# A change to a kernel

A Trainium2 kernel in Tile for eight cores. Each change is traced through the code before it is run; then its result is given, and at the end why.

## The inputs

From the reference program:

~~~python
D_MODEL = 2048
BATCH = 1
SEQ = 512
DEPTH = 1
PLE_DIM = 256
MIX_WIDTH = D_MODEL
LRU_WIDTH = MIX_WIDTH // 2
LRU_BLOCKS = 16
LRU_BLOCK_DIM = LRU_WIDTH // LRU_BLOCKS
CONV_WIDTH = 4
LRU_C = 8.0
HEAD_DIM = 64
N_HEADS = (MIX_WIDTH - LRU_WIDTH) // HEAD_DIM
N_KV = 4
HEADS_PER_KV = N_HEADS // N_KV
KV_W = N_KV * HEAD_DIM
CMP_LEN = 32
CMP_STRIDE = 16
CMP_HIDDEN = 256
SEL_BLOCK = 64
N_SELECT = 16
N_LOCAL_FORCED = 2
WINDOW = 512
Q_BLOCK = 128
SEL_Q_CHUNK = 32
N_BUCKETS = 32
MAX_DISTANCE = 128
D_FF = 4 * D_MODEL
NORM_EPS = 1e-6
NEG_INF = -1e30
FORCE_SCORE = 1e4
IN_SIZES = (LRU_WIDTH, LRU_WIDTH, N_HEADS * HEAD_DIM, KV_W, KV_W, KV_W, KV_W, KV_W, KV_W, 3 * N_HEADS)
IN_DIM = sum(IN_SIZES)
SPLIT_POINTS = tuple(int(v) for v in np.cumsum(IN_SIZES)[:-1])
kernel_name = "hymba_rglru_nsa_hybrid_layer"
~~~

The reference program's inputs, by name, type and shape, before any split over the cores:

~~~text
x: bfloat16 [1, 512, 2048]
p: bfloat16 [1, 1, 512, 256]
norm_mix_pre: bfloat16 [1, 2048]
norm_mix_post: bfloat16 [1, 2048]
norm_mlp_pre: bfloat16 [1, 2048]
norm_mlp_post: bfloat16 [1, 2048]
w_in: bfloat16 [1, 2048, 4656]
conv_w: bfloat16 [1, 4, 1024]
conv_b: bfloat16 [1, 1024]
lru_wa: bfloat16 [1, 16, 64, 64]
lru_ba: bfloat16 [1, 16, 64]
lru_wx: bfloat16 [1, 16, 64, 64]
lru_bx: bfloat16 [1, 16, 64]
lru_lambda: bfloat16 [1, 1024]
cmp_pe_k: bfloat16 [1, 32, 64]
cmp_w1_k: bfloat16 [1, 2048, 256]
cmp_w2_k: bfloat16 [1, 256, 64]
cmp_pe_v: bfloat16 [1, 32, 64]
cmp_w1_v: bfloat16 [1, 2048, 256]
cmp_w2_v: bfloat16 [1, 256, 64]
rel_bias: bfloat16 [32, 16]
gnorm_lru: bfloat16 [1, 1024]
gnorm_nsa: bfloat16 [1, 1024]
w_out: bfloat16 [1, 2048, 2048]
mlp_w1: bfloat16 [1, 2048, 8192]
mlp_w2: bfloat16 [1, 8192, 2048]
ple_gate: bfloat16 [1, 2048, 2048]
ple_proj: bfloat16 [1, 256, 2048]
~~~

## The kernel

This version passes the check below.

~~~python
import math
import numpy as np
import ml_dtypes
import concourse.bass as bass
import concourse.tile as tile
from concourse.libnrt import PhysicalAddress, get_dma_mask_from_physical, logical_to_physical_core_id
from concourse import mybir
BF = mybir.dt.bfloat16
I32 = mybir.dt.int32
ET = mybir.EngineType
F32 = mybir.dt.float32
ALU = mybir.AluOpType
AF = mybir.ActivationFunctionType
AX = mybir.AxisListType
S = 512
D = 2048
KT = 16
NB = 32
EPS = 1e-6
NEG = -1e30
GC = 0.7978845608028654
RADIX = 16
NREV = 992
def input_shard_spec():
    c8 = ("core_a", "core_b", "hbm")
    return {
        "norm_mix_post": (None, c8),
        "norm_mlp_pre": (None, c8),
        "norm_mlp_post": (None, c8),
        "conv_w": (None, None, c8),
        "conv_b": (None, c8),
        "lru_wa": (None, c8, None, None),
        "lru_ba": (None, c8, None),
        "lru_wx": (None, c8, None, None),
        "lru_bx": (None, c8, None),
        "lru_lambda": (None, c8),
        "rel_bias": (None, c8),
        "gnorm_lru": (None, c8),
        "gnorm_nsa": (None, c8),
        "w_out": (None, None, c8),
        "mlp_w1": (None, None, c8),
        "mlp_w2": (None, None, c8),
        "ple_gate": (None, None, c8),
        "ple_proj": (None, None, c8),
    }
def _bucket(n):
    if n < 16:
        return n
    v = 16 + int(math.log(n / 16.0) / math.log(8.0) * 16)
    return min(v, 31)
def _onehot_col(dist):
    col = np.zeros(33, np.float32)
    if dist < 0:
        col[32] = 1.0
        return col
    b = _bucket(dist)
    col[b] += 1.0
    col[31] -= 1.0
    return col
def _consts():
    a = np.zeros((33, 383), np.float32)
    for j in range(383):
        a[:, j] = _onehot_col(480 - (225 + j))
    b = np.zeros((33, NREV), np.float32)
    for i in range(NREV):
        res, quo = i % 16, i // 16
        b[:, res * 62 + quo] = _onehot_col(480 - i)
    oh = np.concatenate([a, b], 1).astype(ml_dtypes.bfloat16)
    m = np.zeros((128, 3, 128), np.float32)
    for i in range(128):
        m[i, 0, i] = 1.0
        m[i, 1, 127 - i] = 1.0
        m[i, 2, (i + 64) % 128] = 1.0
    f = np.zeros((128, 2), np.float32)
    f[:, 0] = (np.arange(128) >= 31)
    return oh, m.reshape(128, 384).astype(ml_dtypes.bfloat16), f
def kernel(tc, ins, outs):
    nc = tc.nc
    V, A, G, T_, SP = nc.vector, nc.scalar, nc.gpsimd, nc.tensor, nc.sync
    out = outs[0][0]
    pid = SP.partition_id()
    grp = SP.snap(pid // 2)
    par = SP.snap(pid % 2)
    vgrp = V.snap(V.partition_id() // 2)
    oh_np, m_np, f_np = _consts()
    oh_d = nc.inline_tensor(oh_np, name="c_onehot")
    m_d = nc.inline_tensor(m_np, name="c_perms")
    f_d = nc.inline_tensor(f_np, name="c_f32")
    NV = 383 + NREV
    vec_d = nc.dram_tensor("vec_scratch", [2, NV], BF)
    from contextlib import ExitStack
    es = ExitStack()
    with es:
        def pool(name, bufs=1):
            return es.enter_context(tc.sbuf_pool(name=name, bufs=bufs))
        cst = pool("cst")
        R1, R2, R3, R4, R5, R6 = (pool(f"R{i}") for i in range(1, 7))
        wk = pool("wk")
        rot = pool("rot", 2)
        psA = es.enter_context(tc.psum_pool(name="psA", bufs=2))
        psS = es.enter_context(tc.psum_pool(name="psS", bufs=4))
        psO = es.enter_context(tc.psum_pool(name="psO", bufs=2))
        es.enter_context(tc.manual_schedule(engines={ET.PE, ET.Activation, ET.DVE, ET.Pool, ET.SP}))
        def mm(shape, name="mm"):
            return psA.tile(shape, F32, tag="mm", name=name)
        def after(dma, ins):
            tc.add_manual_dep(dma.ins, ins.ins.name,
                              mybir.DependencyInfo(mybir.DependencyClass.Sync, mybir.DependencyReason.DATA),
                              reason="load order")
        xst = [R1.tile([128, 4, 512], BF, offset=4096 * i, name=f"xst{i}") for i in range(4)]
        xT = [R1.tile([128, 4, S], BF, offset=16384 + 4096 * i, name=f"xT{i}") for i in range(4)]
        wu = [R2.tile([128, 8, 128], BF, offset=2048 * i, name=f"wu{i}") for i in range(2)]
        wgz = [R2.tile([128, 8, 128], BF, offset=4096 + 2048 * i, name=f"wgz{i}") for i in range(2)]
        cols = [("a", 256, 128), ("q", 384, 128), ("v", 640, 134)]
        wz = {}
        for nm, o, w in cols:
            wz[nm] = R2.tile([128, KT, w], BF, offset=o * KT * 2, name="wz_" + nm)
        cw1 = R2.tile([128, 32, 256], BF, offset=24832, name="cw1")
        oh = R3.tile([33, NV], BF, offset=0, name="oh")
        vrow = R3.tile([2, NV], BF, offset=2752, name="vrow")
        pst = cst.tile([128, 4, 256], BF, name="pst")
        wout = R6.tile([128, KT, 256], BF, offset=0, name="wout")
        wproj = cst.tile([128, 2, 256], BF, name="wproj")
        yl = R5.tile([128, 8, S], BF, offset=0, name="yl")
        yn = [R5.tile([128, 8, 256], BF, offset=8192 + 4096 * i, name=f"yn{i}") for i in range(2)]
        perm = cst.tile([128, 3, 128], BF, name="perm")
        ident, jrev, pswap = perm[:, 0, :], perm[:, 1, :], perm[:, 2, :]
        cf = cst.tile([128, 2], F32, name="cf")
        ones_f = cst.tile([128, 128], BF, name="ones_f")
        ones_b = cst.tile([128, 1], BF, name="ones_b")
        vst = cst.tile([32, 128], BF, name="vst")
        tab = cst.tile([33, 2], BF, name="tab")
        wab = cst.tile([128, 2, 128], BF, name="wab")
        qz = wk.tile([128, 4, S], BF, name="qz")
        vst0 = cst.tile([16, 128], BF, name="vst0")
        vst1 = cst.tile([3, 128], BF, name="vst1")
        hn = cst.tile([128, 4], F32, name="hn")
        vtok = wk.tile([128, 2, 4, 65], BF, name="vtok")
        V.memset(vtok[:], 1.0)
        vcs = wk.tile([32, 65], BF, name="vcs")
        V.memset(vcs[:], 1.0)
        V.memset(tab[32:33, :], NEG)
        V.memset(vst[:], 0.0)
        V.memset(wab[:], 0.0)
        V.memset(ones_f[:], 1.0)
        V.memset(ones_b[:], 1.0)
        up = wk.tile([128, S + 3], F32, name="up")
        V.memset(up[:, 0:3], 0.0)
        kcT = wk.tile([128, 31], BF, name="kcT")
        V.memset(kcT[:], 0.0)
        sel = cst.tile([128, 2, 32], BF, name="sel")
        kS = wk.tile([128, S], BF, name="kS")
        kW = wk.tile([128, S], BF, name="kW")
        xv = ins["x"][0].rearrange("(t p) c -> p t c", p=128)
        win = ins["w_in"][0].rearrange("(k p) c -> p k c", p=128)
        inflight = []
        def ld(out_, in_, us, dep=None):
            d = SP.dma_start(out=out_, in_=in_)
            tot = 0.0
            for prev, u in reversed(inflight):
                if tot >= 2.5:
                    after(d, prev)
                    break
                tot += u
            inflight.append((d, us))
            if dep is not None:
                after(d, dep)
            return d
        def ldw(nm, dst0, col, w):
            ld(wz[nm][:, :, dst0:dst0 + w], win[:, :, bass.ds(col, w)], 2.9 if w == 128 else 1.4)
        wabst = cst.tile([128, 2, 64], BF, name="wabst")
        pest = cst.tile([32, 128], BF, name="pest")
        SP.dma_start(out=perm[:].rearrange("p a b -> p (a b)"), in_=m_d[:, :])
        SP.dma_start(out=vst0[:, :], in_=ins["norm_mix_pre"][0].rearrange("(a b) -> a b", b=128))
        SP.dma_start(out=xst[0][:], in_=xv[:, :, 0:512])
        SP.dma_start(out=vst[0:4, :], in_=ins["conv_w"][0])
        SP.dma_start(out=wu[0][:], in_=win[:, 0:8, bass.ds(pid * 128, 128)])
        SP.dma_start(out=xst[1][:], in_=xv[:, :, 512:1024])
        SP.dma_start(out=tab[0:32, :], in_=ins["rel_bias"][:, :])
        ld(xst[2][:], xv[:, :, 1024:1536], 1.6)
        ld(wgz[0][:], win[:, 0:8, bass.ds(pid * 128 + 1024, 128)], 1.4)
        ld(xst[3][:], xv[:, :, 1536:2048], 1.6)
        ld(oh[:], oh_d[:, :], 0.3)
        ld(wu[1][:], win[:, 8:16, bass.ds(pid * 128, 128)], 1.4)
        ld(wgz[1][:], win[:, 8:16, bass.ds(pid * 128 + 1024, 128)], 1.4)
        G.dma_start(out=vst[4:5, :], in_=ins["conv_b"][:, :])
        G.dma_start(out=vst[7:8, :], in_=ins["lru_lambda"][:, :])
        G.dma_start(out=vst[5:6, :], in_=ins["lru_ba"][0].rearrange("(o a) b -> o (a b)", o=1))
        G.dma_start(out=vst[6:7, :], in_=ins["lru_bx"][0].rearrange("(o a) b -> o (a b)", o=1))
        for j, nm in enumerate(("lru_wa", "lru_wx")):
            G.dma_start(out=wabst[:, j, :], in_=ins[nm][0].rearrange("b i j -> (b i) j"))
        G.dma_start(out=vst[8:9, :], in_=ins["gnorm_lru"][:, :])
        G.dma_start(out=pest[:, 0:64], in_=ins["cmp_pe_v"][0])
        G.dma_start(out=pest[:, 64:128], in_=ins["cmp_pe_k"][0])
        G.dma_start(out=vst1[0:1, :], in_=ins["gnorm_nsa"][:, :])
        G.dma_start(out=vst1[1:3, :], in_=ins["norm_mlp_pre"][0].rearrange("(a b) -> a b", b=128))
        G.dma_start(out=cf[:], in_=f_d[:, :])
        G.memset(qz[:], 0.0)
        G.memset(kS[64:128], 0.0)
        G.memset(kW[0:64], 0.0)
        for k_, r in ((kS, 64), (kS, 96), (kW, 0), (kW, 32)):
            G.memset(k_[r:r + 1], 1.0)
        G.memset(hn[:], -0.5)
        c16 = cst.tile([128, 1], F32, name="c16")
        G.memset(c16[:], 0.0625)
        G.tensor_copy(sel[:], ident[:, 0:2].unsqueeze(2).to_broadcast([128, 2, 32]))
        ldw("a", 0, grp * 64 + 3584 - par * 256, 64)
        ldw("a", 64, grp * 64 + 3072 + par * 1024, 64)
        ldw("q", 0, pid * 128 + 2048, 128)
        ldw("v", 0, grp * 64 + 3840, 64)
        ldw("v", 64, grp * 64 + 4352, 64)
        ldw("v", 128, pid * 6 + 4608, 6)
        for m in range(2):
            for j, nm in enumerate(("cmp_w1_v", "cmp_w1_k")):
                ld(cw1[j * 64:(j + 1) * 64, m * 16:(m + 1) * 16, :],
                   ins[nm][0].rearrange("(l d) h -> d l h", d=64)[:, m * 16:(m + 1) * 16], 1.6)
        cw2 = cst.tile([128, 2, 2, 64], BF, name="cw2")
        ld(cw2[:, 0], ins["cmp_w2_k"][0].rearrange("(m p) d -> p m d", p=128), 0.2)
        ld(cw2[:, 1], ins["cmp_w2_v"][0].rearrange("(m p) d -> p m d", p=128), 0.2)
        base = vec_d[:, :]
        def dram_ap(off, dims):
            return bass.AP(tensor=base.tensor, offset=off, ap=dims)
        bz = cst.tile([128, 2, 256], BF, name="bz")
        bc = cst.tile([128, 2, 56], BF, name="bc")
        gpre = cst.tile([128, 16], F32, name="gpre")
        pt = psS.tile([128, 8, 128], BF, tag="s", name="tpv")
        T_.transpose(pt[:, 0, 0:16], vst0[:, :], ident[0:16, 0:16])
        V.tensor_copy(gpre[:], pt[:, 0, 0:16])
        def bias_rows():
            o = 0
            while o < NV:
                n = min(512, NV - o)
                pv = psS.tile([128, S], F32, tag="s", name="pv")
                T_.matmul(pv[0:2, 0:n], tab[:], oh[:, o:o + n], start=True, stop=True)
                A.copy(vrow[:, o:o + n], pv[0:2, 0:n])
                o += n
        ssx = cst.tile([128, 16], F32, name="ssx")
        def u_mm(c, ps, w):
            for kk in range(4):
                k = c * 4 + kk
                T_.matmul(ps[:], w[k // 8][:, k % 8, :], xT[c][:, kk, :], start=(k == 0), stop=(k == KT - 1))
        vec = cst.tile([128, 16], F32, name="vec")
        peT = cst.tile([128, 32], BF, name="peT")
        cvw, cvb = vec[:, 0:4], vec[:, 4:5]
        gl, gn, gmlp = vec[:, 8:9], vec[:, 9:10], vec[:, 10:12]
        lv = cst.tile([128, 8], F32, name="lv")
        bah, bxh, c1h, c1 = lv[:, 0:1], lv[:, 1:2], lv[:, 2:3], lv[:, 3:4]
        def small_vectors():
            pt = psS.tile([128, 8, 128], BF, tag="s", name="tpv2")
            T_.transpose(pt[:, 0, 0:32], vst[:, :], ident[0:32, 0:32])
            V.tensor_copy(vec[:, 0:9], pt[:, 0, 0:9])
            V.tensor_scalar(out=lv[:, 4:5], in0=vec[:, 7:8], scalar1=-1.0, scalar2=None, op0=ALU.mult)
            V.tensor_scalar(out=lv[:, 0:2], in0=vec[:, 5:7], scalar1=0.5, scalar2=None, op0=ALU.mult)
            V.tensor_tensor(out=lv[:, 5:6], in0=lv[:, 4:5], in1=vec[:, 7:8], op=ALU.min)
            for j in range(2):
                for b in range(2):
                    V.tensor_copy(wab[b * 64:(b + 1) * 64, j, b * 64:(b + 1) * 64], wabst[b * 64:(b + 1) * 64, j, :])
        def rstd(dst, src, n, nm):
            sh = list(src.shape)
            v = rot.tile(sh, F32, tag="nv", name=nm + "_v")
            V.tensor_scalar(out=v[:], in0=src, scalar1=1.0 / n, scalar2=EPS, op0=ALU.mult, op1=ALU.add)
            G.tensor_tensor(out=dst, in0=v[:], in1=hn[:, 0:sh[1]], op=ALU.pow)
        def x_stats(c):
            for t in range(4):
                junk = rot.tile([128, 512], BF, tag="junk2", name="junk")
                acc = ssx[:, t * 4 + c:t * 4 + c + 1]
                if t == 3 and c < 3:
                    V.scalar_tensor_tensor(out=junk[:], in0=xst[c][:, t, :], scalar=1.0, in1=xst[c][:, t, :],
                                           op0=ALU.mult, op1=ALU.mult, accum_out=acc)
                else:
                    A.activation(junk[:], xst[c][:, t, :], AF.Square, accum_out=acc)
        def x_trans(c):
            for kk in range(4):
                k = c * 4 + kk
                pt = psS.tile([128, 8, 128], BF, tag="s", name="tpx")
                for t in range(4):
                    T_.transpose(pt[:, t, :], xst[c][:, t, kk * 128:(kk + 1) * 128], ident)
                V.tensor_scalar(out=xT[c][:, kk, :], in0=pt[:, 0:4].rearrange("p a b -> p (a b)"),
                                scalar1=gpre[:, k:k + 1], scalar2=None, op0=ALU.mult)
        s4 = cst.tile([128, 4], F32, name="s4")
        rx = cst.tile([128, 4], F32, name="rx")
        dg = wk.tile([128, 2, 4, 128], BF, name="dg")
        rxp = wk.tile([128, 4], BF, name="rxp")
        rxd = wk.tile([128, 2, 4], F32, name="rxd")
        Rx = cst.tile([128, S], F32, name="Rx")
        wflat = vtok[:].rearrange("p a b c -> p (a b c)")
        pg = mm([128, S], "pg")
        for _ in range(5):
            T_.matmul(pg[:], wflat[:, 0:128], wflat[:, 0:S], start=True, stop=True)
        x_trans(0); x_stats(0)
        pu = mm([128, S], "pu")
        u_mm(0, pu, wu)
        for _ in range(2):
            T_.matmul(pg[:], wflat[:, 0:128], wflat[:, 0:S], start=True, stop=True)
        x_trans(1); x_stats(1)
        u_mm(1, pu, wu)
        x_trans(2); x_stats(2)
        u_mm(0, pg, wgz)
        x_trans(3); x_stats(3)
        V.reduce_sum(s4[:], ssx[:].rearrange("p (t c) -> p t c", t=4), axis=AX.X)
        rstd(rx[:], s4[:], D, "rx")
        u_mm(1, pg, wgz)
        small_vectors()
        A.activation(lv[:, 6:7], lv[:, 5:6], AF.Exp)
        A.activation(lv[:, 7:8], lv[:, 6:7], AF.Ln, bias=1.0)
        bias_rows()
        G.dma_start(out=vec_d[:, :], in_=vrow[:])
        V.tensor_copy(rxp[:], rx[:])
        V.tensor_copy(rxd[:, 0], rxp[:])
        V.tensor_tensor(out=rxd[:, 1], in0=rx[:], in1=rxd[:, 0], op=ALU.subtract)
        for t in range(4):
            for r in range(2):
                V.tensor_scalar(out=dg[:, r, t, :], in0=ident, scalar1=rxd[:, r, t:t + 1], scalar2=None, op0=ALU.mult)
        u_mm(2, pu, wu); u_mm(2, pg, wgz)
        pr = psS.tile([128, S], F32, tag="s", name="pr")
        for r in range(2):
            T_.matmul(pr[:], ones_f[:], dg[:, r].rearrange("p a b -> p (a b)"), start=(r == 0), stop=(r == 1))
        A.copy(Rx[:], pr[:])
        u_mm(3, pu, wu); u_mm(3, pg, wgz)
        def zmm(nm, name, spare=False, ps=None, ks=range(KT)):
            if ps is None:
                ps = psS.tile([128, S], F32, tag="s", name=name) if spare else mm([128, S], name)
            for k in ks:
                T_.matmul(ps[:], wz[nm][:, k, :], xT[k // 4][:, k % 4, :], start=(k == 0), stop=(k == KT - 1))
            return ps
        groups = [list(range(8))]
        def gather(cc, sem, dst, src, pat):
            inc = cc.remote_dma_broadcast_einops(dst, src, remote_sem=sem, repeat=pat)
            cc.wait_inc(sem, inc, acquire=[dst])
        P3 = "R p f -> S p R f"
        V.tensor_tensor(out=up[:, 3:], in0=pu[:], in1=Rx[:], op=ALU.mult)
        za = zmm("a", "za", True)
        xc = R1.tile([128, S], F32, offset=2048, name="xc")
        V.tensor_scalar(out=xc[:], in0=up[:, 3:], scalar1=cvw[:, 3:4], scalar2=cvb, op0=ALU.mult, op1=ALU.add)
        V.scalar_tensor_tensor(out=lv[:, 5:6], in0=lv[:, 4:5], scalar=0.0, in1=lv[:, 7:8], op0=ALU.max, op1=ALU.add)
        for j in range(3):
            V.scalar_tensor_tensor(out=xc[:], in0=up[:, j:j + S], scalar=cvw[:, j:j + 1], in1=xc[:],
                                   op0=ALU.mult, op1=ALU.add)
        xcb = wk.tile([128, S], BF, name="xcb")
        V.tensor_copy(xcb[:], xc[:])
        pq = zmm("q", "pq", ks=range(6))
        p_r = psS.tile([128, S], F32, tag="s", name="p_r")
        T_.matmul(p_r[:], wab[:, 0, :], xcb[:], start=True, stop=True)
        p_i = psS.tile([128, S], F32, tag="s", name="p_i")
        T_.matmul(p_i[:], wab[:, 1, :], xcb[:], start=True, stop=True)
        gz = R1.tile([128, S], F32, offset=4096, name="gz")
        V.tensor_tensor(out=gz[:], in0=pg[:], in1=Rx[:], op=ALU.mult)
        V.tensor_scalar(out=lv[:, 2:3], in0=lv[:, 5:6], scalar1=-4.0, scalar2=None, op0=ALU.mult)
        V.tensor_scalar(out=lv[:, 3:4], in0=lv[:, 5:6], scalar1=-8.0, scalar2=None, op0=ALU.mult)
        zab = wk.tile([128, S], BF, name="zab")
        V.tensor_tensor(out=zab[:], in0=za[:], in1=Rx[:], op=ALU.mult)
        zs = R4.tile([128, 8, S], BF, offset=0, name="zs")
        with tc.collective(replica_groups=groups, sems=1, shared_outs=[zs[:]], stream="kv") as ca:
            gather(ca, ca.sems[0], zs[:], zab[:], P3)
        G.dma_start(out=bz[:], in_=dram_ap(0, [[1, 128], [NV, 2], [1, 256]]))
        for a in range(8):
            G.dma_start(out=bc[a * 16:(a + 1) * 16, :, 0:55], in_=dram_ap(383 + a, [[62, 16], [NV, 2], [1, 55]]))
        tr = R1.tile([128, S], F32, offset=6144, name="tr")
        A.activation(tr[:], p_r[:], AF.Tanh, scale=0.5, bias=bah)
        ti = R1.tile([128, S], F32, offset=8192, name="ti")
        A.activation(ti[:], p_i[:], AF.Tanh, scale=0.5, bias=bxh)
        g2 = R1.tile([128, S], F32, offset=10240, name="g2")
        A.activation(g2[:], gz[:], AF.Square)
        la = R1.tile([128, S], F32, offset=12288, name="la")
        A.activation(la[:], tr[:], AF.Exp, scale=c1h, bias=c1h)
        A.activation(tr[:], tr[:], AF.Exp, scale=c1, bias=c1)
        pt = psS.tile([128, 8, 128], BF, tag="s", name="tpv3")
        T_.transpose(pt[:, 0, 0:32], pest[:, :], ident[0:32, 0:32])
        T_.transpose(pt[:, 1, 0:3], vst1[:, :], ident[0:3, 0:3])
        zmm("q", "pq", ps=pq, ks=range(6, KT))
        V.tensor_copy(peT[:], pt[:, 0, 0:32])
        V.tensor_copy(vec[:, 9:12], pt[:, 1, 0:3])
        V.tensor_scalar(out=g2[:], in0=g2[:], scalar1=0.044715, scalar2=1.0, op0=ALU.mult, op1=ALU.add)
        V.scalar_tensor_tensor(out=ti[:], in0=ti[:], scalar=1.0, in1=xc[:], op0=ALU.add, op1=ALU.mult)
        V.tensor_tensor(out=g2[:], in0=g2[:], in1=gz[:], op=ALU.mult)
        A.activation(g2[:], g2[:], AF.Tanh, scale=GC)
        V.tensor_scalar(out=tr[:], in0=tr[:], scalar1=1.0 - 2.0 ** -24, scalar2=-1.0, op0=ALU.min, op1=ALU.mult)
        A.activation(tr[:], tr[:], AF.Sqrt, scale=0.0625, bias=c16[:])
        qsb = wk.tile([128, S], BF, name="qsb")
        V.scalar_tensor_tensor(out=qsb[:], in0=pq[:], scalar=0.125, in1=Rx[:], op0=ALU.mult, op1=ALU.mult)
        sg = wk.tile([128, 4, 6], F32, name="sg")
        rxh = wk.tile([128, 4], F32, name="rxh")
        V.tensor_scalar(out=rxh[:], in0=rx[:], scalar1=0.5, scalar2=None, op0=ALU.mult)
        pvs = {}
        def v_mm(t):
            pv = mm([128, S], "pvt") if t < 2 else psS.tile([128, S], F32, tag="s", name="pvt")
            pvs[t] = pv
            for k in range(KT):
                T_.matmul(pv[:, 0:134], xT[k // 4][:, k % 4, t * 128:(t + 1) * 128], wz["v"][:, k, :],
                          start=(k == 0), stop=(k == KT - 1))
        def v_ev(t):
            pv = pvs[t]
            V.tensor_scalar(out=vtok[:, :, t, 0:64], in0=pv[:, 0:128].rearrange("p (a d) -> p a d", a=2),
                            scalar1=rx[:, t:t + 1], scalar2=None, op0=ALU.mult)
            V.tensor_scalar(out=sg[:, t, :], in0=pv[:, 128:134], scalar1=rxh[:, t:t + 1], scalar2=None, op0=ALU.mult)
        v_mm(0)
        pqs = psS.tile([128, S], F32, tag="s", name="pqs")
        T_.matmul(pqs[:], pswap, qsb[:], start=True, stop=True)
        v_mm(1)
        A.copy(qz[0:64, 2, :], qsb[0:64, :])
        A.copy(qz[64:128, 1, :], qsb[64:128, :])
        A.copy(qz[0:64, 3, :], pqs[0:64, :])
        A.copy(qz[64:128, 0, :], pqs[64:128, :])
        G.tensor_tensor(out=ti[:], in0=ti[:], in1=tr[:], op=ALU.mult)
        v_ev(0)
        V.scalar_tensor_tensor(out=gz[:], in0=g2[:], scalar=1.0, in1=gz[:], op0=ALU.add, op1=ALU.mult)
        tcb = wk.tile([128, S], BF, name="tcb")
        lo, hi = slice(0, 64), slice(64, 128)
        def pick(dst, ps_, odd):
            V.tensor_copy(dst[ps_, :], zs[ps_, bass.ds(vgrp * 2 + odd, 1), :].rearrange("p r t -> p (r t)"))
        pick(tcb, lo, 1); pick(tcb, hi, 0)
        blk = wk.tile([128, 32, 31], BF, name="blk")
        tview = bass.AP(tensor=tcb[:].tensor, offset=tcb[:].offset, ap=[list(tcb[:].ap[0]), [1, 32], [16, 31]])
        V.tensor_tensor(out=blk[:], in0=tview, in1=peT[:].unsqueeze(2).to_broadcast([128, 32, 31]), op=ALU.add)
        v_ev(1)
        v_mm(2); v_mm(3)
        pick(kS, lo, 0); pick(kW, hi, 1)
        v_ev(2)
        v_ev(3)
        A.activation(sg[:], sg[:], AF.Tanh)
        ylo = wk.tile([128, S], BF, name="ylo")
        hg = [R4.tile([128, 8, 2, 256], BF, offset=8192 * i, name=f"hg{i}") for i in range(2)]
        cc1 = es.enter_context(ExitStack())
        ssl = cst.tile([128, 8, 4], F32, name="ssl")
        ssn = [cst.tile([128, 8, 2], F32, name=f"ssn{i}") for i in range(2)]
        sso = [cst.tile([128, 8, 2], F32, name=f"sso{i}") for i in range(2)]
        ssh = [cst.tile([128, 8, 2], F32, name=f"ssh{i}") for i in range(2)]
        cc = cc1.enter_context(tc.collective(
            replica_groups=groups, sems=10,
            shared_outs=[t[:] for t in [yl, ssl, *yn, *ssn, *sso, *hg]]))
        semi = iter(cc.sems)
        ylg = wk.tile([128, S], BF, name="ylg")
        nmx = [R1.tile([128, 128], BF, offset=29696 + 256 * t, name=f"nmx{t}") for t in range(4)]
        mTc = [R1.tile([128, 256], BF, offset=30720 + 512 * i, name=f"mTc{i}") for i in range(2)]
        for m_ in (*nmx, *mTc):
            G.memset(m_[:], 0.0)
        V.tensor_tensor_scan(tr[:], la[:], ti[:], 0.0, ALU.mult, ALU.add)
        G.tensor_tensor(out=ylo[:], in0=tr[:], in1=gz[:], op=ALU.mult)
        G.tensor_tensor(out=ylg[:], in0=ylo[:], in1=gl.to_broadcast([128, S]), op=ALU.mult)
        gather(cc, next(semi), yl[:], ylg[:], P3)
        ysq = wk.tile([128, S], BF, name="ysq")
        wo_v = ins["w_out"][0].rearrange("(k p) c -> p k c", p=128)
        ld(pst[:], ins["p"][0, 0].rearrange("(t p) c -> p t c", p=128), 0.8)
        ld(wproj[:], ins["ple_proj"][0].rearrange("(k p) c -> p k c", p=128), 0.4)
        ld(wout[:, 0:8], wo_v[:, 0:8], 1.6)
        ld(wout[:, 8:16], wo_v[:, 8:16], 1.6)
        xo = cst.tile([128, 4, 256], BF, name="xo")
        ld(xo[:], xv[:, :, bass.ds(pid * 256, 256)], 0.8)
        gp = cst.tile([128, 2, 256], BF, name="gp")
        for j, nm in enumerate(("norm_mix_post", "norm_mlp_post")):
            ld(gp[:, j], ins[nm][0:1, :].to_broadcast([128, 256]), 0.2)
        w1v = ins["mlp_w1"][0].rearrange("(k p) c -> p k c", p=128)
        w1c = [R3.tile([128, KT, 256], BF, offset=8192 * i, name=f"w1c{i}") for i in range(4)]
        def ld_w1(i, dep=None):
            for hh in range(2):
                ld(w1c[i][:, 8 * hh:8 * hh + 8], w1v[:, 8 * hh:8 * hh + 8, i * 256:(i + 1) * 256], 1.6, dep)
        ld_w1(0)
        ld_w1(1)
        def ld_w2(lo, hi, dep):
            for i in range(lo, hi):
                if i < 8:
                    ld(w2[i][:], w2v[:, 8 * i:8 * i + 8], 1.6, dep)
                else:
                    ld(wg[:, 8 * (i - 8):8 * (i - 7)], wgv[:, 8 * (i - 8):8 * (i - 7)], 1.6, dep)
        w2 = [R2.tile([128, 8, 256], BF, offset=4096 * i, name=f"w2_{i}") for i in range(8)]
        wg = R2.tile([128, KT, 256], BF, offset=32768, name="wg")
        w2v = ins["mlp_w2"][0].rearrange("(k p) c -> p k c", p=128)
        wgv = ins["ple_gate"][0].rearrange("(k p) c -> p k c", p=128)
        hcb = wk.tile([128, 2, 2, 31], BF, name="hcb")
        phk = mm([128, 2, 31], "phk")
        phv = mm([128, 2, 31], "phv")
        def cmp_hidden():
            for m in range(2):
                for l in range(32):
                    T_.matmul(phk[:, m, :], cw1[64:128, l, m * 128:(m + 1) * 128], blk[64:128, l, :],
                              start=(l == 0), stop=(l == 31))
                    T_.matmul(phv[:, m, :], cw1[0:64, l, m * 128:(m + 1) * 128], blk[0:64, l, :],
                              start=(l == 0), stop=(l == 31))
        h1 = wk.tile([128, 2, 2, 31], F32, name="h1")
        h2_ = wk.tile([128, 2, 2, 31], F32, name="h2c")
        def cmp_act():
            V.tensor_copy(h1[:, 0], phk[:])
            V.tensor_copy(h1[:, 1], phv[:])
            V.tensor_tensor(out=h2_[:], in0=h1[:], in1=h1[:], op=ALU.mult)
            V.tensor_scalar(out=h2_[:], in0=h2_[:], scalar1=0.044715, scalar2=1.0, op0=ALU.mult, op1=ALU.add)
            V.tensor_tensor(out=h2_[:], in0=h2_[:], in1=h1[:], op=ALU.mult)
            A.activation(h2_[:], h2_[:], AF.Tanh, scale=GC)
        def cmp_fin():
            pkc = mm([128, 2, 64], "pkc")
            for m in range(2):
                T_.matmul(pkc[0:64, 0, 0:31], cw2[:, 0, m, :], hcb[:, 0, m, :], start=(m == 0), stop=(m == 1))
            for m in range(2):
                T_.matmul(pkc[0:31, 1, :], hcb[:, 1, m, :], cw2[:, 1, m, :], start=(m == 0), stop=(m == 1))
            V.tensor_scalar(out=kcT[0:64, :], in0=pkc[0:64, 0, 0:31], scalar1=0.5, scalar2=None, op0=ALU.mult)
            V.tensor_scalar(out=vcs[0:31, 0:64], in0=pkc[0:31, 1, :], scalar1=0.5, scalar2=None, op0=ALU.mult)
        cmp_hidden()
        def lru_sq():
            psq = psS.tile([128, S], F32, tag="s", name="psq")
            for t in range(4):
                T_.matmul(psq[:, t:t + 1], ysq[:, t * 128:(t + 1) * 128], ones_b[:], start=True, stop=True)
            sslo = cst.tile([128, 4], F32, name="sslo")
            V.tensor_copy(sslo[:], psq[:, 0:4])
            gather(cc, next(semi), ssl[:], sslo[:], P3)
        pTa = [[R1.tile([128, 384], BF, offset=16384 + 768 * j, name=f"pTa0_{j}") for j in range(4)],
               [R1.tile([128, 896], BF, offset=20480 + 1792 * j, name=f"pTa1_{j}") for j in range(4)]]
        pTc = [R1.tile([32, 2, 256], BF, offset=27648 + 1024 * i, name=f"pTc{i}") for i in range(2)]
        nmc = [cst.tile([128, 4], BF, name=f"nmc{i}") for i in range(2)]
        po = {}
        PJ = (1, 3, 0, 2)
        def qs(j, lo, hi):
            return qz[:, PJ.index(j), lo * 128:hi * 128]
        def keys(j):
            return (kS, kW)[j % 2]
        def scores(t, gs=None, later=None):
            n = (t + 1) * 128
            per = (4, 2, 1, 1)[t]
            for g0 in (range(0, 4, per) if gs is None else gs):
                ps = psS.tile([128, per, 512 // per], F32, tag="s", name="ps")
                for g in range(per):
                    j = PJ[g0 + g]
                    T_.matmul(ps[:, g, 0:n], qs(j, t, t + 1), keys(j)[:, 0:n], start=True, stop=False)
                    w = min(n, 256)
                    T_.matmul(ps[:, g, n - w:n], jrev, bz[:, j // 2, 256 - w:256], start=False, stop=True)
                def red(g0=g0, ps=ps):
                    V.tensor_reduce(nmx[t][:].rearrange("p (g c) -> p g c", c=32)[:, g0:g0 + per, 0], ps[:, :, 0:n], axis=AX.X, op=ALU.max, negate=True)
                if later is None:
                    red()
                else:
                    later.append(red)
        def max_rows(half):
            pt = psS.tile([128, 8, 128], BF, tag="s", name="tpm")
            for i in range(2):
                T_.transpose(pt[:, i, :], nmx[half * 2 + i][:], ident)
            for p in (2, 0, 3, 1):
                r = slice(32 * p, 32 * p + 1)
                V.tensor_copy(qz[r, p, half * 256:half * 256 + 256], pt[r, 0:2, :].rearrange("p a b -> p (a b)"))
        def probs(half, j):
            h = j // 2
            dst = pTa[half][j]
            lo = half * 2
            for b0 in range(0, lo + 2, 2):
                ps = psS.tile([128, S], F32, tag="s", name="pst")
                o = 0
                for b in (b0, b0 + 1):
                    f = max(b, lo)
                    w = (lo + 2 - f) * 128
                    bq = [q for q in range(f, lo + 2) if q - b in (0, 1)]
                    T_.matmul(ps[:, o:o + w], keys(j)[:, b * 128:(b + 1) * 128], qs(j, f, lo + 2), start=True, stop=not bq)
                    for q in bq:
                        d = 128 if q == b else 0
                        T_.matmul(ps[:, o + (q - f) * 128:o + (q - f) * 128 + 128], bz[:, h, d:d + 128], jrev,
                                  start=False, stop=(q == bq[-1]))
                    o += w
                A.activation(dst[:, b0 * 256:b0 * 256 + o], ps[:, 0:o], AF.Exp)
        def pv(half, j):
            h, a = j // 2, j % 2
            for i in range(2):
                t = half * 2 + i
                if t not in po:
                    po[t] = psO.tile([128, 6, 65], F32, tag="o", name="po")
                for b in range(t + 1):
                    if b <= half * 2:
                        c0 = b * 256 + i * 128
                    else:
                        c0 = b * 256
                    T_.matmul(po[t][:, h * 3 + 1 + a, :], pTa[half][j][:, c0:c0 + 128], vtok[:, a, b, :],
                              start=(b == 0), stop=(b == t))
        def cmp_scores(half, later=None):
            ps = psS.tile([128, 4, 128], F32, tag="s", name="psc")
            for i in range(2):
                t = half * 2 + i
                for h in range(2):
                    o = ps[:, 2 * i + h, 0:31]
                    T_.matmul(o, qs(2 * h, t, t + 1), kcT[:], start=True, stop=False)
                    T_.matmul(o, jrev, bc[:, h, 8 * (3 - t):8 * (3 - t) + 31], start=False, stop=True)
            def red():
                V.tensor_reduce(nmc[half][:], ps[:, :, 0:31], axis=AX.X, op=ALU.max, negate=True)
            if later is None:
                red()
            else:
                later.append(red)
        def cmp_rows(half):
            pt = psS.tile([128, 8, 128], BF, tag="s", name="tpmc")
            for i in range(2):
                T_.transpose(pt[0:2, i, :], nmc[half][:, 2 * i:2 * i + 2], ident)
            V.tensor_copy(mTc[half][0:2], pt[0:2, 0:2, :].rearrange("p a b -> p (a b)"))
        def cmp_probs(half):
            lo = half * 2
            ps = psS.tile([128, 2, 256], F32, tag="s", name="pstc")
            for h in range(2):
                T_.matmul(ps[0:31, h, :], kcT[:], qs(2 * h, lo, lo + 2), start=True, stop=False)
                for i in range(2):
                    c0 = 8 * (3 - lo - i)
                    T_.matmul(ps[0:31, h, i * 128:(i + 1) * 128], bc[:, h, c0:c0 + 31], jrev, start=False, stop=False)
                T_.matmul(ps[0:31, h, :], sel[:, h, 0:31], mTc[half][:], start=False, stop=True)
            A.activation(pTc[half][0:31], ps[0:31], AF.Exp)
        def cmp_pv(half):
            for i in range(2):
                t = half * 2 + i
                for h in range(2):
                    T_.matmul(po[t][:, h * 3, :], pTc[half][0:31, h, i * 128:(i + 1) * 128], vcs[0:31, :], start=True, stop=True)
        pT = R1.tile([128, 2, S], BF, offset=14336, name="pT")
        ppj = cst.tile([128, 4, 256], BF, name="ppj")
        def p_proj():
            for k in range(2):
                pt = psA.tile([128, 8, 128], BF, tag="mm", name="tpp")
                for t in range(4):
                    T_.transpose(pt[:, t, :], pst[:, t, k * 128:(k + 1) * 128], ident)
                A.copy(pT[:, k, :], pt[:, 0:4].rearrange("p a b -> p (a b)"))
            yield
            for t in range(4):
                pp = psS.tile([128, 256], F32, tag="s", name="pp")
                for k in range(2):
                    T_.matmul(pp[:], pT[:, k, t * 128:(t + 1) * 128], wproj[:, k, :], start=(k == 0), stop=(k == 1))
                A.activation(ppj[:, t, :], pp[:], AF.Copy, scale=0.5)
                yield
        ssno = [cst.tile([128, 2], F32, name=f"ssno{i}") for i in range(2)]
        ssoo = [cst.tile([128, 2], F32, name=f"ssoo{i}") for i in range(2)]
        ssho = [cst.tile([128, 2], F32, name=f"ssho{i}") for i in range(2)]
        ynT = [cst.tile([128, 256], BF, name=f"ynT{i}") for i in range(2)]
        ytbs, yts = {}, {}
        last = {}
        def norm(half):
            ts = (half * 2, half * 2 + 1)
            cf6 = rot.tile([128, 2, 6], F32, tag="cf6", name="cf6")
            yt = R1.tile([128, 2, 128], F32, offset=2048 + 1024 * half, name="yt")
            yw = R1.tile([128, 2, 6, 64], F32, offset=4096 + 3072 * half, name="yw")
            ytb = rot.tile([128, 2, 128], BF, tag="ytb", name="ytb")
            ytbs[half] = ytb
            yts[half] = yt
            for i, t in enumerate(ts):
                V.reciprocal(cf6[:, i, :], po[t][:, :, 64])
            V.tensor_tensor(out=cf6[:], in0=cf6[:], in1=sg[:, ts[0]:ts[0] + 2, :], op=ALU.mult)
            for i, t in enumerate(ts):
                V.tensor_tensor(out=yw[:, i], in0=po[t][:, :, 0:64], in1=cf6[:, i].unsqueeze(2).to_broadcast([128, 6, 64]), op=ALU.mult)
            w3 = yw[:].rearrange("p i (h a) d -> p (i h) a d", a=3)
            yv = yt[:].rearrange("p i (h d) -> p (i h) d", h=2)
            V.tensor_tensor(out=yv, in0=w3[:, :, 0], in1=w3[:, :, 1], op=ALU.add)
            V.tensor_tensor(out=ytb[:].rearrange("p i (h d) -> p (i h) d", h=2), in0=yv, in1=w3[:, :, 2], op=ALU.add)
        def send_yn(half):
            ptn = psS.tile([128, 8, 128], BF, tag="s", name="tpn")
            for i in range(2):
                T_.transpose(ptn[:, i, :], ytbs[half][:, i], ident)
            last["yn", half] = V.tensor_scalar(out=ynT[half][:], in0=ptn[:, 0:2].rearrange("p a b -> p (a b)"), scalar1=gn, scalar2=None, op0=ALU.mult)
            gather(cc, next(semi), yn[half][:], ynT[half][:], P3)
            for i in range(2):
                A.activation(yts[half][:, i], ytbs[half][:, i], AF.Square, accum_out=ssno[half][:, i:i + 1])
            gather(cc, next(semi), ssn[half][:], ssno[half][:], P3)
        rl = cst.tile([128, 4], F32, name="rl")
        sl4 = cst.tile([128, 4], F32, name="sl4")
        hres = cst.tile([128, 4, 256], F32, name="hres")
        def outproj(half):
            o = rot.tile([128, 2, 256], F32, tag="o", name="o")
            pls = []
            for i in range(2):
                t = half * 2 + i
                pl = mm([128, 2, 256], "pl")
                pls.append(pl)
                for k in range(8):
                    T_.matmul(pl[:, 0, :], yl[:, k, t * 128:(t + 1) * 128], wout[:, k, :], start=(k == 0), stop=(k == 7))
            yield
            for i in range(2):
                t = half * 2 + i
                A.activation(o[:, i, :], pls[i][:, 0, :], AF.Copy, scale=rl[:, t:t + 1])
            yield
            rn = rot.tile([128, 2], F32, tag="rn", name="rn")
            sn2 = rot.tile([128, 2], F32, tag="sn2", name="sn2")
            V.reduce_sum(sn2[:], ssn[half][:].rearrange("p r t -> p t r"), axis=AX.X)
            rstd(rn[:], sn2[:], 1024, f"rn{half}")
            for i in range(2):
                pn = mm([128, 2, 256], "pn")
                for k in range(8):
                    T_.matmul(pn[:, 0, :], yn[half][:, k, i * 128:(i + 1) * 128], wout[:, 8 + k, :], start=(k == 0), stop=(k == 7))
                V.scalar_tensor_tensor(out=o[:, i, :], in0=pn[:, 0, :], scalar=rn[:, i:i + 1], in1=o[:, i, :], op0=ALU.mult, op1=ALU.add)
                junk = rot.tile([128, 256], BF, tag="junk2", name="junk2")
                A.activation(junk[:], o[:, i, :], AF.Square, accum_out=ssoo[half][:, i:i + 1])
                if i == 0:
                    yield
            gather(cc, next(semi), sso[half][:], ssoo[half][:], P3)
            yield
            so2 = rot.tile([128, 2], F32, tag="so2", name="so2")
            ro = rot.tile([128, 2], F32, tag="ro", name="ro")
            V.reduce_sum(so2[:], sso[half][:].rearrange("p r t -> p t r"), axis=AX.X)
            rstd(ro[:], so2[:], D, f"ro{half}")
            hgT = cst.tile([128, 2, 256], BF, name=f"hgT{half}")
            hbs = []
            for i in range(2):
                t = half * 2 + i
                V.scalar_tensor_tensor(out=o[:, i, :], in0=o[:, i, :], scalar=ro[:, i:i + 1], in1=gp[:, 0, :], op0=ALU.mult, op1=ALU.mult)
            for i in range(2):
                hb = rot.tile([128, 256], BF, tag="hb", name="hb")
                V.tensor_tensor(out=hb[:], in0=o[:, i, :], in1=xo[:, half * 2 + i, :], op=ALU.add)
                hbs.append(hb)
            yield
            pt = psS.tile([128, 2, 2, 128], BF, tag="s", name="tph")
            for i in range(2):
                for m in range(2):
                    T_.transpose(pt[:, m, i, :], hbs[i][:, m * 128:(m + 1) * 128], ident)
            for m in range(2):
                last[half] = V.tensor_scalar(out=hgT[:, m, :], in0=pt[:, m].rearrange("p a b -> p (a b)"), scalar1=gmlp[:, m:m + 1], scalar2=None, op0=ALU.mult)
            gather(cc, next(semi), hg[half][:].rearrange("p r m t -> p r (m t)"), hgT[:].rearrange("p m t -> p (m t)"), P3)
            yield
            for i in range(2):
                t = half * 2 + i
                V.tensor_tensor(out=hres[:, t, :], in0=o[:, i, :], in1=xo[:, t, :], op=ALU.add)
                junk = rot.tile([128, 256], BF, tag="junk2", name="junk2")
                A.activation(junk[:], hres[:, t, :], AF.Square, accum_out=ssho[half][:, i:i + 1])
            yield
        def adv(g, n=1):
            for _ in range(n):
                next(g, None)
        pj = p_proj()
        cmp_act()
        scores(0)
        V.scalar_tensor_tensor(out=hcb[:], in0=h2_[:], scalar=1.0, in1=h1[:], op0=ALU.add, op1=ALU.mult)
        scores(1)
        cmp_fin()
        A.activation(ysq[:], ylo[:], AF.Square)
        red0 = []
        scores(2, (0,), red0)
        max_rows(0)
        adv(pj)
        cmp_scores(0)
        lru_sq()
        probs(0, 0)
        cmp_rows(0)
        probs(0, 1); pv(0, 0)
        V.tensor_scalar(out=sg[:], in0=sg[:], scalar1=0.5, scalar2=0.5, op0=ALU.mult, op1=ALU.add)
        V.tensor_scalar(out=sg[:, 0, :].rearrange("p (r a) -> p r a", r=2)[:, :, 0],
                        in0=sg[:, 0, :].rearrange("p (r a) -> p r a", r=2)[:, :, 0],
                        scalar1=cf[:, 0:1], scalar2=None, op0=ALU.mult)
        red0[0]()
        probs(0, 2); pv(0, 1); cmp_probs(0)
        scores(2, (1,))
        probs(0, 3); pv(0, 2); cmp_pv(0)
        scores(2, (2,))
        pv(0, 3)
        red2 = []
        scores(2, (3,), red2)
        cmp_scores(1, red2)
        scores(3, (0,), red2)
        norm(0)
        op0, op1 = outproj(0), outproj(1)
        adv(op0)
        V.reduce_sum(sl4[:], ssl[:].rearrange("p r t -> p t r"), axis=AX.X)
        rstd(rl[:], sl4[:], 1024, "rl")
        send_yn(0)
        adv(op0)
        ld_w1(2, last["yn", 0])
        for r in red2:
            r()
        scores(3, (1, 2, 3))
        adv(op0)
        max_rows(1); cmp_rows(1)
        adv(op0)
        probs(1, 0)
        probs(1, 1); pv(1, 0)
        adv(op0)
        probs(1, 2); pv(1, 1)
        cmp_probs(1)
        adv(op0)
        probs(1, 3); pv(1, 2); cmp_pv(1); pv(1, 3)
        norm(1)
        adv(op1, 2)
        adv(pj, 1)
        send_yn(1)
        adv(op0)
        ld_w1(3, last["yn", 1])
        ld_w2(0, 3, last["yn", 1])
        hid = [[R1.tile([128, 8, 2, 256], BF, offset=8192 * i, name=f"hid0_{i}") for i in range(4)], []]
        ho = [R5.tile([128, 4, 512], BF, offset=4096 * i, name=f"ho{i}") for i in range(2)]
        phs = {}
        def up_mm(half, mp, ms=(0, 1)):
            if 0 in ms:
                phs[half, mp] = mm([128, 2, 256], "ph")
            ph = phs[half, mp]
            for m in ms:
                for k in range(KT):
                    T_.matmul(ph[:, m, :], w1c[mp][:, k, m * 128:(m + 1) * 128], hg[half][:, k // 2, k % 2, :],
                              start=(k == 0), stop=(k == KT - 1))
        def up_ev(half, mp):
            rl_ = rot.tile([128, 512], BF, tag="relu", name="rl_")
            A.activation(rl_[:], phs[half, mp][:].rearrange("p a b -> p (a b)"), AF.Relu)
            last["up", half, mp] = V.tensor_tensor(out=ho[half][:, mp], in0=rl_[:], in1=rl_[:], op=ALU.mult)
        def mlp_up(half, mp):
            up_mm(half, mp)
            up_ev(half, mp)
        def send_hid(c2, sem, half, mp):
            gather(c2, sem, hid[half][mp][:].rearrange("p r m t -> p r (m t)"), ho[half][:, mp], P3)
        mlp_up(0, 0)
        ld_w2(3, 10, last["up", 0, 0])
        adv(pj, 8)
        adv(op1, 2)
        up_mm(0, 1)
        adv(op1)
        up_ev(0, 1)
        up_mm(0, 2, (0,))
        adv(op1)
        up_mm(0, 2, (1,))
        up_ev(0, 2)
        cc1.close()
        with tc.collective(replica_groups=groups, sems=6, shared_outs=[t[:] for t in [*hid[0], *ssh]], stream="hid0") as c2:
            for mp in range(3):
                send_hid(c2, c2.sems[mp], 0, mp)
            adv(op1)
            mlp_up(0, 3)
            send_hid(c2, c2.sems[3], 0, 3)
            for h in range(2):
                gather(c2, c2.sems[4 + h], ssh[h][:], ssho[h][:], P3)
        for mp in range(4):
            mlp_up(1, mp)
            hid[1].append(R3.tile([128, 8, 2, 256], BF, offset=8192 * mp, name=f"hid1_{mp}"))
        with tc.collective(replica_groups=groups, sems=4, shared_outs=[t[:] for t in hid[1]], stream="hid1") as c2:
            for mp in range(4):
                send_hid(c2, c2.sems[mp], 1, mp)
        h2g = [R4.tile([128, 8, 2, 128], BF, offset=4096 * i, name=f"h2g{i}") for i in range(4)]
        ssf = [cst.tile([128, 8, 1], F32, name=f"ssf{i}") for i in range(4)]
        ssfo = [cst.tile([128, 1], F32, name=f"ssfo{i}") for i in range(4)]
        outr = [(R5 if t < 2 else R6).tile([128, 8, 256], BF, offset=(8192 if t < 2 else 0) + 4096 * (t % 2), name=f"outr{t}")
                for t in range(4)]
        c3 = es.enter_context(tc.collective(replica_groups=groups, sems=12,
                                            shared_outs=[t[:] for t in [*h2g, *ssf, *outr]], stream="post"))
        sem3 = iter(c3.sems)
        h2 = hres
        rh = cst.tile([128, 4], F32, name="rh")
        fs = {}
        def rh_calc(half):
            sh2 = rot.tile([128, 2], F32, tag="sh2", name="sh2")
            V.reduce_sum(sh2[:], ssh[half][:].rearrange("p r t -> p t r"), axis=AX.X)
            V.tensor_scalar(out=sh2[:], in0=sh2[:], scalar1=1.0 / D, scalar2=EPS, op0=ALU.mult, op1=ALU.add)
            V.reciprocal(rh[:, 2 * half:2 * half + 2], sh2[:])
        def down(t):
            half, i = t // 2, t % 2
            pf = mm([128, 256], "pf")
            for n in range(64):
                mp, r, m = n // 16, n // 2 % 8, n % 2
                T_.matmul(pf[:], hid[half][mp][:, r, m, i * 128:(i + 1) * 128], w2[r][:, mp * 2 + m, :], start=(n == 0), stop=(n == 63))
                if n == 31:
                    yield
            f = rot.tile([128, 256], F32, tag="f", name="f")
            fs[t] = f
            A.activation(f[:], pf[:], AF.Copy, scale=rh[:, t:t + 1])
            junk = rot.tile([128, 256], BF, tag="junk2", name="junk2")
            A.activation(junk[:], f[:], AF.Square, accum_out=ssfo[t][:])
            gather(c3, next(sem3), ssf[t][:], ssfo[t][:], P3)
            yield
        hbp, obs, obf = {}, {}, {}
        def post_a(t):
            f = fs[t]
            sf = rot.tile([128, 1], F32, tag="sf", name="sf")
            rf = rot.tile([128, 1], F32, tag="rf", name="rf")
            V.reduce_sum(sf[:], ssf[t][:].rearrange("p r t -> p (r t)"), axis=AX.X)
            rstd(rf[:], sf[:], D, f"rf{t}")
            if t == 3:
                V.tensor_tensor(out=obs[0][:], in0=obs[0][:], in1=ppj[:, 0, :], op=ALU.mult)
            V.scalar_tensor_tensor(out=f[:], in0=f[:], scalar=rf[:], in1=gp[:, 1, :], op0=ALU.mult, op1=ALU.mult)
            hb = rot.tile([128, 256], BF, tag="hb", name="hb2")
            V.tensor_tensor(out=hb[:], in0=f[:], in1=hres[:, t, :], op=ALU.add)
            hbp[t] = hb
        def post_b(t):
            f, hb = fs[t], hbp[t]
            h2T = rot.tile([128, 2, 128], BF, tag="h2T", name="h2T")
            pt = psS.tile([128, 8, 128], BF, tag="s", name="tph2")
            for m in range(2):
                T_.transpose(pt[:, m, :], hb[:, m * 128:(m + 1) * 128], ident)
            V.tensor_copy(h2T[:], pt[:, 0:2, :])
            gather(c3, next(sem3), h2g[t][:].rearrange("p r m t -> p r (m t)"), h2T[:].rearrange("p m t -> p (m t)"), P3)
            if t < 3:
                res(t)
        def res(t):
            V.tensor_tensor(out=h2[:, t, :], in0=fs[t][:], in1=hres[:, t, :], op=ALU.add)
            V.tensor_tensor(out=h2[:, t, :], in0=h2[:, t, :], in1=ppj[:, t, :], op=ALU.add)
        def ple_a(t):
            pgt = psS.tile([128, 256], F32, tag="s", name="pgt")
            for k in range(KT):
                T_.matmul(pgt[:], h2g[t][:, k // 2, k % 2, :], wg[:, k, :], start=(k == 0), stop=(k == KT - 1))
            th = rot.tile([128, 256], F32, tag="th", name="th")
            obs[t] = th
            A.activation(th[:], pgt[:], AF.Tanh, scale=0.5)
        def ple_b(t):
            th = obs[t]
            if t:
                V.tensor_tensor(out=th[:], in0=th[:], in1=ppj[:, t, :], op=ALU.mult)
            ob = cst.tile([128, 256], BF, name=f"ob{t}")
            V.tensor_tensor(out=ob[:], in0=th[:], in1=h2[:, t, :], op=ALU.add)
            A.copy(outr[t][:, 0, :], ob[:])
            obf[t] = ob
        rh_calc(0)
        rh_calc(1)
        d = [down(t) for t in range(4)]
        adv(d[0], 2)
        adv(d[1]); post_a(0); adv(d[1])
        post_b(0)
        adv(d[2]); post_a(1); post_b(1); adv(d[2])
        adv(d[3]); post_a(2); post_b(2)
        adv(d[3])
        ple_a(0)
        ple_a(1)
        post_a(3)
        ple_b(0)
        post_b(3)
        ple_b(1)
        res(3)
        ple_a(2)
        ple_b(2)
        ple_a(3)
        ple_b(3)
        osem = [next(sem3) for _ in range(4)]
        for arm in tc.SwitchCoreId([ET.Pool, ET.SP], n=256):
            chip0 = arm.logical - arm.logical % 8
            def phys(r):
                return PhysicalAddress.from_phys(logical_to_physical_core_id(chip0 + r, arm.node_id_4) % 128,
                                                 node_id=arm.node_id_4)
            dst = phys(0)
            def mask(src):
                return get_dma_mask_from_physical(src.phys, dst.phys)
            rank = arm.logical % 8
            for t in range(4):
                if rank:
                    c3.remote_dma(outr[t][:, rank, :], obf[t][:], remote_sem=osem[t], pid=dst.pnc,
                                  routing_id=dst.rid, dma_engine_mask=mask(arm.pa))
                else:
                    c3.wait_inc(osem[t], sum(bin(mask(phys(r))).count("1") for r in range(1, 8)), acquire=[outr[t][:]])
                    SP.dma_start(out=out[t * 128:(t + 1) * 128, :], in_=outr[t][:].rearrange("p r c -> p (r c)"))
~~~

## The check

Each version is built for the chip and then run in the instruction-level simulator with its race detector on. The run must end, and the outputs must be finite and agree with the reference within bounds. A version can fail by a data race, a semaphore race, a deadlock, NaN or inf, wrong values, a read of memory that it has not written, or a refusal by the build. The simulator fills memory that was never written with NaN and refuses most reads of bytes that still belong to an earlier tile. Tile gives a tile its slot at its first write; tiles of one tag take their slots in the order in which the code first writes them, while other ready work may be reordered; a deadlock over slots is found when the kernel is built. The race detector takes semaphore waits and drains, with what follows from them, as order. Queue order serves between TensorE's matmuls and transposes, except in the row-tile case below; on another engine it does not order a compute instruction's write after an earlier compute instruction's read, whatever the distance. It also counts as data races, when nothing orders them, two engines on one PSUM bank and 32-partition quadrant, reads included; two matmuls from different row tiles of one tiling mode into one bank and quadrant; and two Pool instructions in which different Q7 cores both read or both write the same 16 partitions, the cores being counted from each operand's start partition. A wait on an engine's compute instruction covers its earlier compute instructions. Most reads of SBUF or PSUM bytes last written under another tensor's name are refused, padding included.

## Change 1, to the kernel above

~~~diff
--- before.py
+++ after.py
@@ -818,7 +818,7 @@
         ssfo = [cst.tile([128, 1], F32, name=f"ssfo{i}") for i in range(4)]
         outr = [(R5 if t < 2 else R6).tile([128, 8, 256], BF, offset=(8192 if t < 2 else 0) + 4096 * (t % 2), name=f"outr{t}")
                 for t in range(4)]
-        c3 = es.enter_context(tc.collective(replica_groups=groups, sems=12,
+        c3 = es.enter_context(tc.collective(replica_groups=groups, sems=13,
                                             shared_outs=[t[:] for t in [*h2g, *ssf, *outr]], stream="post"))
         sem3 = iter(c3.sems)
         h2 = hres
@@ -906,6 +906,7 @@
         ple_a(3)
         ple_b(3)
         osem = [next(sem3) for _ in range(4)]
+        sent = next(sem3)
         for arm in tc.SwitchCoreId([ET.Pool, ET.SP], n=256):
             chip0 = arm.logical - arm.logical % 8
             def phys(r):
@@ -918,7 +919,10 @@
             for t in range(4):
                 if rank:
                     c3.remote_dma(outr[t][:, rank, :], obf[t][:], remote_sem=osem[t], pid=dst.pnc,
-                                  routing_id=dst.rid, dma_engine_mask=mask(arm.pa))
+                                  routing_id=dst.rid, dma_engine_mask=mask(arm.pa), local_sem=sent)
                 else:
                     c3.wait_inc(osem[t], sum(bin(mask(phys(r))).count("1") for r in range(1, 8)), acquire=[outr[t][:]])
                     SP.dma_start(out=out[t * 128:(t + 1) * 128, :], in_=outr[t][:].rearrange("p r c -> p (r c)"))
+            if rank:
+                c3.wait_inc(sent, 4 * bin(mask(arm.pa)).count("1"), acquire_for_writing=[obf[t][:] for t in range(4)],
+                            block_collective=True)
~~~

### Trace

1. The diff, hunk by hunk.
   - `sems=12` becomes `sems=13` in the "post" collective `c3`.
   - `sent = next(sem3)` is taken after `osem`.
   - The sending arm's `c3.remote_dma` gains `local_sem=sent`.
   - After the `t` loop, ranks other than 0 get `c3.wait_inc(sent, 4 * bin(mask(arm.pa)).count("1"), acquire_for_writing=[obf[t][:] for t in range(4)], block_collective=True)`.
   - No tile, PSUM bank, pool tag or tensor shape changes.

2. Does `next(sem3)` run out or return a semaphore already in use? Draws from `sem3`: `down(t)` takes one for each of four `ssf` gathers, `post_b(t)` one for each of four `h2g` gathers, and `osem` four. That is 12, all of the old count. The thirteenth draw, `sent`, is index 12 of 13. It is distinct from the rest and drawn once. The iterator does not raise.

3. Does the semaphore count exceed the core's supply? The skill's overview gives 256 hardware semaphores per core, of which some are reserved. The printed collectives use 1, 10, 6, 4 and now 13. Even if none were reused, the sum is 34, against 33 before. Tile's own processors take 27. One more fits on these numbers.

4. What does `sent` reach on a sender? For rank 1, the loop issues `remote_dma` at t = 0, 1, 2, 3, each with mask `mask(arm.pa)`. The receiver's existing wait, `sum(bin(mask(phys(r))).count("1") for r in range(1, 8))`, counts one increment per engine bit of each sender's mask for one `t`. If the local semaphore moves by the same unit, one DMA adds n, where n is the popcount, and four add 4n. The wait asks for `4 * bin(mask(arm.pa)).count("1")`, which is 4n. Rank 7 has its own mask on both sides of that equation, so its total also agrees.

5. Could an intermediate value meet the wait early, with four DMAs sharing one semaphore? The Trainium skill's DMA page warns that two in-flight DMAs on one semaphore can satisfy a threshold meant for the first. Here the only threshold is the full total, 4n. It cannot be reached until every engine of all four DMAs has incremented. No partial wait on `sent` exists, so one set of increments meets it.

6. Does rank 0 hang or leave a mismatch? On rank 0, `if rank:` is false. It issues no `remote_dma` and skips the added wait. Its four `osem` waits are untouched, and the `remote_sem` increments are still sent by seven cores. No wait depends on `sent` at a remote core, so no cycle across cores arises: senders wait for their own DMAs, which need no action from rank 0 after the collective is open.

7. Is `obf[t]` in the acquire list legal, and does the name `t` collide? The list comprehension has its own `t` in Python 3. `obf` holds keys 0 to 3, filled by `ple_b(0)` to `ple_b(3)`. Each is a distinct `cst` tile `ob0` to `ob3`, written in full by `V.tensor_tensor(out=ob[:], ...)` before the switch. The DMA only reads these as source; `acquire_for_writing` names the right side of that hazard, a later write after a read. They are not in `shared_outs`, which lists the destinations.

8. Who performs the new wait inside `SwitchCoreId([ET.Pool, ET.SP])`? The arm covers Pool and SP. The existing receiver wait uses the same method within the same `SwitchCoreId`, while the sends come from the collective too. The definitions of `local_sem`, `acquire_for_writing` and `block_collective` are not printed, nor is the default completion handling when `local_sem` is omitted. If `block_collective=True` puts the wait on the issuing Pool queue, the four sends precede it there and complete without it, so it is not self-blocking. The Trainium skill does not say how these keywords lower.

9. Is there a new race on the data? The change adds no write to `ob`, `outr` or `out`. `A.copy(outr[t][:, 0, :], ob[:])` and the remote writes to slot `rank` in 1..7 still touch disjoint 256-column rows. The receiver's `acquire=[outr[t][:]]` precedes the output DMA as before. The wait only delays the sender's end until its sources have been read.

10. Weighing. The draws match 13, the threshold equals four masks of increments, only senders wait, and the sources are fully written. The riskiest addition is the wait on `sent`; `4 * bin(mask(arm.pa)).count("1")` against four sends with that same mask closes it. Values are unaffected. What remains is how the unprinted keyword arguments act. The forecast is a pass.

Verdict before the run: it passes the check (chance of passing: 80 in 100).

### Result

The version passed the check.

## Why change 1 passed

A near version failed with a semaphore race:

~~~text
concourse.bass_interp.WorkerRaceCondition: Worker process crashed during simulation: 2 (exit code 1), 3 (exit code 1), 4 (exit code 1), 5 (exit code 1), 6 (exit code 1), 7 (exit code 1), 8 (exit code 1)
Worker 2 raised bass_rust.SemaphoreRace: Pool (I-7337) clears semaphore 101:collective_0_88 from 112 to 0 but is not ordered after these increments of it, which may then land after it:
Pool (I-2210) (incremented it to 64)
Pool (I-2211) (incremented it to 80)
Pool (I-2212) (incremented it to 96)
Pool (I-2213) (incremented it to 112)
(The other workers' errors are in this exception's `raised`, and on stderr.)
~~~

From that version to this one:

~~~diff
--- before.py
+++ after.py
@@ -924,2 +924,5 @@
                     c3.wait_inc(osem[t], sum(bin(mask(phys(r))).count("1") for r in range(1, 8)), acquire=[outr[t][:]])
                     SP.dma_start(out=out[t * 128:(t + 1) * 128, :], in_=outr[t][:].rearrange("p r c -> p (r c)"))
+            if rank:
+                c3.wait_inc(sent, 4 * bin(mask(arm.pa)).count("1"), acquire_for_writing=[obf[t][:] for t in range(4)],
+                            block_collective=True)
~~~

The place most likely to break is the end of life of `sent`. Each sending core's four sends now raise a local semaphore through `local_sem=sent`, and something on that core must be ordered after those increments before the semaphore is cleared.

The near version keeps `local_sem=sent` but announces no count for it. Its run stops on workers 2 to 8, seven of the eight, likely the seven cores with nonzero rank. Worker 2's message has Pool clearing `collective_0_88` "from 112 to 0" without order after four Pool increments "to 64", "to 80", "to 96" and "to 112". The last three rise by 16 each, and four equal steps of 16 would give 64, not 112. If the first step was also 16, that semaphore already stood at 48 before it; what raised it to 48 is not printed.

The lines that differ are `c3.wait_inc(sent, 4 * bin(mask(arm.pa)).count("1"), ...)` under `if rank:`. `block_collective=True` makes this a Pool wait, and every announced count is also waited for at the end of a Tile kernel. The total covers all four sends, so the later clear is ordered after every increment. Rank 0 issues no such send and skips it.

On a chip. No chip run of this version is shown, and a pass in the simulator leaves that open.

The trace in hindsight. Step 4 decided it: four sends against a total of four masks. Step 5 supports it, since only the full total is awaited. 

The trace tested whether the wait could be met early or hang, but did not ask what orders the clear of `sent`, which the near run shows to be the live risk. Step 4 rested on an "If" about the unit of the local increment, and step 8 left the keywords' lowering open. The result settles that the announced total is reached and covers the increments; as for the keywords of step 8, `block_collective=True` makes a Pool wait that holds this collective's later sends, signals and waits.

To carry over. When a remote send gains a `local_sem`, check that the same core announces a `wait_inc` for the full total of all its sends on that semaphore, on exactly the arms that send, because the later clear must be ordered after every increment.
